# A change to a kernel

A Trainium2 kernel in Tile for eight cores. Each change is traced through the code before it is run; then its result is given, and at the end why.

## The reference

~~~python
import jax, jax.numpy as jnp
from jax import lax
import numpy as np
D_MODEL = 1024
BATCH = 1
SEQ = 512
DEPTH = 2
CHUNK = 128
SGU_GROUPS = 8
SGU_WIDTH = D_MODEL
SGU_GROUP_DIM = SGU_WIDTH // SGU_GROUPS
SB_HEADS = 8
SB_HEAD_DIM = 128
SB_WIDTH = SB_HEADS * SB_HEAD_DIM
Q_BLOCK = 128
D_FF = 4 * D_MODEL
CONV_WIDTH = 3
N_MOD = 6
EPS = 1e-6
IN_COLS = 2 * SGU_WIDTH + 3 * SB_WIDTH + 2 * D_MODEL
kernel_name = "hybrid_sgu_stickbreaking_convffn_trunk"
def _rmsnorm(x, g):
    xf = x.astype(jnp.float32)
    y = xf * lax.rsqrt(jnp.mean(xf * xf, axis=-1, keepdims=True) + EPS)
    return (y * g.astype(jnp.float32)).astype(x.dtype)
def _layernorm(x, g):
    xf = x.astype(jnp.float32)
    mu = jnp.mean(xf, axis=-1, keepdims=True)
    var = jnp.mean(jnp.square(xf - mu), axis=-1, keepdims=True)
    return ((xf - mu) * lax.rsqrt(var + EPS) * g.astype(jnp.float32)).astype(x.dtype)
def _modulate(h, shift, scale):
    return h * (1.0 + scale[:, None, :]) + shift[:, None, :]
def _chunked_sgu(u, v, g_sgu, w_spatial, b_spatial):
    b, s, _ = v.shape
    vn = _layernorm(v, g_sgu)
    vc = vn.reshape(b, s // CHUNK, CHUNK, SGU_GROUPS, SGU_GROUP_DIM)
    causal = jnp.tril(jnp.ones((CHUNK, CHUNK), dtype=bool))
    w_masked = jnp.where(causal[None], w_spatial, 0.0).astype(v.dtype)
    f = jnp.einsum('gts,bcsgd->bctgd', w_masked, vc)
    f = f + jnp.transpose(b_spatial, (1, 0)).astype(v.dtype)[None, None, :, :, None]
    return u * f.reshape(b, s, SGU_WIDTH)
def _stick_breaking_attention(q, k, v):
    b, h, s, dh = q.shape
    nb = s // Q_BLOCK
    scale = SB_HEAD_DIM ** -0.5
    qf = q.astype(jnp.float32) * scale
    kf = k.astype(jnp.float32)
    vf = v.astype(jnp.float32)
    outs = []
    for i in range(nb):
        kv_len = (i + 1) * Q_BLOCK
        qb = qf[:, :, i * Q_BLOCK:kv_len]
        z = jnp.einsum('bhqd,bhkd->bhqk', qb, kf[:, :, :kv_len])
        q_pos = i * Q_BLOCK + jnp.arange(Q_BLOCK)
        mask = jnp.arange(kv_len)[None, :] < q_pos[:, None]
        log_1m_beta = jnp.where(mask, jax.nn.log_sigmoid(-z), 0.0)
        suffix = lax.cumsum(log_1m_beta, axis=3, reverse=True)
        attn = jnp.exp(jnp.where(mask, z + suffix, -jnp.inf))
        outs.append(jnp.einsum('bhqk,bhkd->bhqd', attn, vf[:, :, :kv_len]))
    out = jnp.concatenate(outs, axis=2)
    out = jnp.transpose(out, (0, 2, 1, 3)).reshape(b, s, h * dh)
    return out.astype(v.dtype)
def _token_mixer(h, w_in, g_sgu, w_spatial, b_spatial, w_a_out, w_b_out, w_o):
    b, s, _ = h.shape
    proj = h @ w_in
    split_at = np.cumsum([SGU_WIDTH, SGU_WIDTH, SB_WIDTH, SB_WIDTH, SB_WIDTH, D_MODEL])
    u_a, v_a, q_b, k_b, v_b, gate_a, gate_b = jnp.split(proj, split_at, axis=-1)
    y_a = _chunked_sgu(jax.nn.gelu(u_a, approximate=False), jax.nn.gelu(v_a, approximate=False),
                       g_sgu, w_spatial, b_spatial) @ w_a_out
    to_heads = lambda t: jnp.transpose(t.reshape(b, s, SB_HEADS, SB_HEAD_DIM), (0, 2, 1, 3))
    y_b = _stick_breaking_attention(to_heads(q_b), to_heads(k_b), to_heads(v_b)) @ w_b_out
    merged = jax.nn.sigmoid(gate_a) * y_a + jax.nn.sigmoid(gate_b) * y_b
    return merged @ w_o
def _conv_ffn(h, w_up, conv_w, conv_b, w_down):
    s = h.shape[1]
    up = h @ w_up
    up_p = jnp.pad(up, ((0, 0), (CONV_WIDTH - 1, 0), (0, 0)))
    conv = conv_b[None, None, :]
    for kk in range(CONV_WIDTH):
        conv = conv + conv_w[kk][None, None, :] * up_p[:, kk:kk + s, :]
    a, bval = jnp.split(conv, 2, axis=-1)
    return (jax.nn.gelu(a, approximate=True) * bval) @ w_down
def setup_float32(seed: int = 0) -> dict:
    key = jax.random.key(0)
    ks = jax.random.split(key, 20)
    L, D = DEPTH, D_MODEL
    nrm = lambda k, shape, sc: jax.random.normal(k, shape, jnp.float32) * sc
    return {
        "x": nrm(ks[0], (BATCH, SEQ, D), 1.0),
        "c": nrm(ks[1], (BATCH, D), 1.0),
        "w_ada": nrm(ks[2], (L, D, N_MOD * D), 0.1 * D ** -0.5),
        "b_ada": nrm(ks[3], (L, N_MOD * D), 0.05),
        "g_pre_mix": 1.0 + nrm(ks[4], (L, D), 0.05),
        "g_post_mix": 1.0 + nrm(ks[5], (L, D), 0.05),
        "g_pre_ffn": 1.0 + nrm(ks[6], (L, D), 0.05),
        "g_post_ffn": 1.0 + nrm(ks[7], (L, D), 0.05),
        "w_in": nrm(ks[8], (L, D, IN_COLS), D ** -0.5),
        "g_sgu": 1.0 + nrm(ks[9], (L, SGU_WIDTH), 0.05),
        "w_spatial": nrm(ks[10], (L, SGU_GROUPS, CHUNK, CHUNK), CHUNK ** -0.5),
        "b_spatial": 1.0 + nrm(ks[11], (L, SGU_GROUPS, CHUNK), 0.1),
        "w_a_out": nrm(ks[12], (L, SGU_WIDTH, D), SGU_WIDTH ** -0.5),
        "w_b_out": nrm(ks[13], (L, SB_WIDTH, D), SB_WIDTH ** -0.5),
        "w_o": nrm(ks[14], (L, D, D), D ** -0.5),
        "w_up": nrm(ks[15], (L, D, 2 * D_FF), D ** -0.5),
        "conv_w": nrm(ks[16], (L, CONV_WIDTH, 2 * D_FF), CONV_WIDTH ** -0.5),
        "conv_b": nrm(ks[17], (L, 2 * D_FF), 0.02),
        "w_down": nrm(ks[18], (L, D_FF, D), D_FF ** -0.5),
    }
def reference_float32(x, c, w_ada, b_ada, g_pre_mix, g_post_mix, g_pre_ffn, g_post_ffn,
              w_in, g_sgu, w_spatial, b_spatial, w_a_out, w_b_out, w_o,
              w_up, conv_w, conv_b, w_down):
    c_act = jax.nn.silu(c)
    for l in range(DEPTH):
        mod = c_act @ w_ada[l] + b_ada[l]
        shift_m, scale_m, gate_m, shift_f, scale_f, gate_f = jnp.split(mod, N_MOD, axis=-1)
        h = _modulate(_rmsnorm(x, g_pre_mix[l]), shift_m, scale_m)
        y = _token_mixer(h, w_in[l], g_sgu[l], w_spatial[l], b_spatial[l],
                         w_a_out[l], w_b_out[l], w_o[l])
        x = x + (1.0 + gate_m)[:, None, :] * _rmsnorm(y, g_post_mix[l])
        h = _modulate(_rmsnorm(x, g_pre_ffn[l]), shift_f, scale_f)
        y = _conv_ffn(h, w_up[l], conv_w[l], conv_b[l], w_down[l])
        x = x + (1.0 + gate_f)[:, None, :] * _rmsnorm(y, g_post_ffn[l])
    return x
_drawn_inputs = setup_float32
def setup_float32(seed=0):
    import zlib
    import numpy as np
    out = dict(_drawn_inputs(seed))
    spreads = {}
    factors = {}
    for name, (base, spread) in spreads.items():
        noise = np.random.default_rng([zlib.crc32(name.encode()), seed]).standard_normal(out[name].shape)
        drawn = base * np.exp(spread * noise) if base else spread * noise
        out[name] = __import__('jax').numpy.asarray(drawn.astype(out[name].dtype))
    for name, factor in factors.items():
        out[name] = (out[name] * factor).astype(out[name].dtype)
    return out
def setup_inputs():
    return {k: jnp.asarray(v).astype(jnp.bfloat16) for k, v in setup_float32(0).items()}
def reference(**inputs):
    out = reference_float32(**{k: v.astype(jnp.float32) for k, v in inputs.items()})
    return jax.tree.map(lambda v: v.astype(jnp.bfloat16), out)
~~~

## The kernel

This version passes the check below. Parts that the changes do not touch are left out, as marked.

~~~python
from contextlib import ExitStack
import numpy as np
import ml_dtypes
import concourse.bass as bass
from concourse import mybir
C3 = ("core_a", "core_b", "hbm")
AF = mybir.ActivationFunctionType
ALU = mybir.AluOpType
BF = mybir.dt.bfloat16
F32 = mybir.dt.float32
I32 = mybir.dt.int32
EPS = 1e-6
GROUPS = [list(range(8))]
NOSYNC = mybir.DependencyInfo(mybir.DependencyClass.NoSync, mybir.DependencyReason.DATA)
SYNC = mybir.DependencyInfo(mybir.DependencyClass.Sync, mybir.DependencyReason.DATA)
def input_shard_spec():
    return {
        "w_a_out": (None, None, C3),
        "w_b_out": (None, None, C3),
        "w_o": (None, C3, None),
        "w_down": (None, C3, None),
        "w_spatial": (None, C3, None, None),
        "b_spatial": (None, C3, None),
        "g_sgu": (None, C3),
    }
# ... lines 26 to 40 left out
def kernel(tc, ins, outs):
    nc = tc.nc
    pid = nc.sync.partition_id()
    V, S, P, T = nc.vector, nc.scalar, nc.gpsimd, nc.tensor
    with (
# ... lines 46 to 48 left out
        tc.tile_pool(name="drm", bufs=1, space=bass.MemoryType.DRAM) as dp,
# ... lines 50 to 52 left out
    ):
        loads, depth, gate = [], [6], []
        def ld(out, in_):
            d = nc.sync.dma_start(out=out, in_=in_)
            if len(loads) >= depth[0]:
                tc.add_manual_dep(d.ins, loads[-depth[0]].ins.name, SYNC, reason="load depth")
            if gate:
                tc.add_manual_dep(d.ins, gate.pop().ins.name, SYNC, reason="load gate")
            loads.append(d)
            return d
        gathered = {n + str(l): xp.tile([128, 8, nt], F32, name=f"e_{n}{l}")
                    for l in range(2) for n, nt in (("a0", 2), ("a1", 4))}
        hmix, hffn, ufa, ata = ([xp.tile([128, 8, 256], BF, name=f"{n}{h}") for h in range(2)]
                                for n in ("hmix", "hffn", "ufa", "ata"))
        stall = [xp.tile([128, 8, 4], F32, name=f"sta{h}") for h in range(2)]
        rcm = [xp.tile([128, 2, 1024], BF, name=f"rcm{h}") for h in range(2)]
        oall = [dp.tile([8, 32, 1024], BF, name=f"oall{h}") for h in range(2)]
        landing = [*gathered.values(), *hmix, *hffn, *ufa, *ata, *stall, *rcm, *oall]
        cc = everything.enter_context(tc.collective(replica_groups=GROUPS, shared_outs=[t[:] for t in landing], sems=34))
        sems = iter(cc.sems)
        def exchange(out, in_, pattern, acquire, a2a=False):
            s = next(sems)
            inc = cc.remote_dma_broadcast_einops(out, in_, remote_sem=s, **{"rearrange" if a2a else "repeat": pattern})
            cc.wait_inc(s, inc, acquire=[acquire])
        ctab = nc.inline_tensor(_const_table(), name="ctab")
        cst = wp.tile([128, 128 * 8 + 16], BF, name="cst")
        crow = wp.tile([128, 8], BF, name="crow")
        ld(crow[:], ins["c"][0].rearrange("(p k) -> p k", k=8))
        ada0, ada1 = [None, None], [None, None]
        def load_ada0(l):
            ada0[l] = wp.tile([128, 8, 256], BF, name=f"ada0_{l}", tag="ada0")
            src = ins["w_ada"][l, :, 0:2048].rearrange("(p k) (r c) -> p k r c", k=8, r=8)
            ld(ada0[l][:], src[:, :, bass.ds(pid, 1), :].rearrange("p k r c -> p k (r c)"))
        def load_ada1(l):
            ada1[l] = wp.tile([128, 8, 512], BF, name=f"ada1_{l}", tag="ada1")
            src = ins["w_ada"][l, :, 2048:6144].rearrange("(p k) (r c) -> p k r c", k=8, r=8)
            for h in range(2):
                ld(ada1[l][:, 4 * h:4 * h + 4], src[:, 4 * h:4 * h + 4, bass.ds(pid, 1), :].rearrange("p k r c -> p k (r c)"))
        load_ada0(0)
        x0 = wp.tile([32, 2, 1024], BF, name="x0")
# ... lines 93 to 97 left out
        rows = wp.tile([64, 128], BF, name="rows")
        rows2 = wp.tile([128, 128], BF, name="rows2")
        cvr = wp.tile([16, 512], BF, name="cvr")
        wsp = wp.tile([128, 2, 128], BF, name="wsp")
        bsp = wp.tile([128, 2, 128], BF, name="bsp")
        nc.sync.dma_start(out=rows2[0:96, :], in_=ins["b_ada"].rearrange("l (k c) -> (l k) c", c=128))
        for v, nm, q in ((0, "g_pre_mix", nc.scalar), (1, "g_post_mix", nc.scalar), (2, "g_pre_ffn", nc.gpsimd), (3, "g_post_ffn", nc.gpsimd)):
            q.dma_start(out=rows[16 * v:16 * v + 16, :], in_=ins[nm].rearrange("l (k c) -> (l k) c", c=128))
        S.preload_act_table_set("gelu_and_others")
        kon = wp.tile([128, 2], F32, name="kon")
# ... lines 108 to 110 left out
        win = [wp.tile([128, 8, 7, 128], BF, name=f"win{l}", tag=f"win{l}") for l in range(2)]
        wao = [wp.tile([128, 8, 128], BF, name=f"wao{l}") for l in range(2)]
        wbo = [wp.tile([128, 8, 128], BF, name=f"wbo{l}") for l in range(2)]
        woo = [wp.tile([128, 1024], BF, name=f"woo{l}") for l in range(2)]
        wup = [wp.tile([128, 8, 2, 512], BF, name="wup0"), None]
        wdn = [wp.tile([128, 4, 1024], BF, name=f"wdn{l}") for l in range(2)]
        def load_win(l):
            v = ins["w_in"][l].rearrange("(k p) (s r c) -> p k s r c", p=128, s=7, r=8)
            for s in (1, 4, 0, 5, 6, 2, 3):
                ld(win[l][:, :, s], v[:, :, s, bass.ds(pid, 1), :].rearrange("p k r c -> p k (r c)"))
        def load_mix(l):
            ld(wao[l][:], ins["w_a_out"][l].rearrange("(k p) n -> p k n", p=128))
            ld(wbo[l][:], ins["w_b_out"][l].rearrange("(k p) n -> p k n", p=128))
            ld(woo[l][:], ins["w_o"][l])
        def load_ffn(l):
            if l == 1:
                wup[1] = wp.tile([128, 8, 2, 512], BF, name="wup1", tag="win0")
            v = ins["w_up"][l].rearrange("(k p) (s r c) -> p k s r c", p=128, s=2, r=8)
            for k in range(0, 8, 2):
                for s in range(2):
                    ld(wup[l][:, k:k + 2, s], v[:, k:k + 2, s, bass.ds(pid, 1), :].rearrange("p k r c -> p k (r c)"))
            for j in range(0, 4, 2):
                ld(wdn[l][:, j:j + 2], ins["w_down"][l].rearrange("(j p) n -> p j n", p=128)[:, j:j + 2])
        depth[0] = 2
        load_win(0)
        nc.sync.dma_start(out=bsp[:], in_=ins["b_spatial"].rearrange("l o t -> o l t").broadcast_to([128, 2, 128]))
        nc.sync.dma_start(out=cvr[0:12, :], in_=ins["conv_w"].rearrange("l kk (s r f) -> (l kk s) r f", s=2, r=8)[
            :, bass.ds(pid, 1)].rearrange("a r f -> a (r f)"))
        nc.sync.dma_start(out=cvr[12:16, :], in_=ins["conv_b"].rearrange("l (s r f) -> (l s) r f", s=2, r=8)[
            :, bass.ds(pid, 1)].rearrange("a r f -> a (r f)"))
        load_ada1(0)
        load_mix(0)
        load_ffn(0)
        rT = wp.tile([128, 64], F32, name="rT")
        rT2 = wp.tile([128, 98], F32, name="rT2")
        cvT = wp.tile([128, 16, 4], F32, name="cvT")
        wst = wp.tile([128, 2, 128], BF, name="wst")
        def small_first():
            pr2 = psm.tile([128, 98], F32, name="pr2", tag="ps")
            T.matmul(pr2[:], rows2[0:98, :], cst[0:98, 0:98], start=True, stop=True)
            V.tensor_copy(rT2[:], pr2[:])
            pr = psm.tile([128, 64], F32, name="pr", tag="ps")
            T.matmul(pr[:], rows[:], cst[0:64, 0:64], start=True, stop=True)
            V.tensor_copy(rT[:], pr[:])
        def small_wsp():
            pw = psm.tile([128, 2, 128], F32, name="pw", tag="ps")
            for l in range(2):
                T.matmul(pw[:, l], wsp[:, l], ident, start=True, stop=True)
            V.tensor_tensor(wst[:], pw[:], lower.unsqueeze(1).broadcast_to([128, 2, 128]), ALU.mult)
        def small_conv():
            pc = psm.tile([128, 4, 16], F32, name="pc", tag="ps")
            for j in range(4):
                T.matmul(pc[:, j], cvr[:, j * 128:j * 128 + 128], cst[0:16, 0:16], start=True, stop=True)
            V.tensor_copy(cvT[:], pc[:].rearrange("p j i -> p i j"))
        def gvec(v, l):
            return rT[:, (v * 2 + l) * 8:(v * 2 + l) * 8 + 8]
        def convw(l, kk):
            o = (l * 3 + kk) * 2
            return cvT[:, o:o + 2].rearrange("p s j -> p (s j)")
        def convb(l):
            return cvT[:, 12 + 2 * l:14 + 2 * l].rearrange("p s j -> p (s j)")
        cth = wp.tile([128, 8], F32, name="cth")
        S.activation(cth[:], crow[:], AF.Tanh, scale=0.5)
        csg = wp.tile([128, 8], F32, name="csg")
        V.tensor_scalar(csg[:], cth[:], 0.5, 0.5, ALU.mult, ALU.add)
        cact = wp.tile([128, 8], BF, name="cact")
        V.tensor_tensor(cact[:], csg[:], crow[:], ALU.mult)
        raw = {}
        def ada_send(l, piece):
            w, nt = (ada0[l], 2) if piece == 0 else (ada1[l], 4)
            name = f"a{piece}{l}"
            ps = psm.tile([128, nt], F32, name="ps_" + name, tag="ps")
            for j in range(nt):
                for k in range(8):
                    T.matmul(ps[:, j:j + 1], w[:, k, j * 128:j * 128 + 128], cact[:, k:k + 1],
                             start=k == 0, stop=k == 7)
            mine = xp.tile([128, nt], F32, name="m_" + name)
            V.tensor_copy(mine[:], ps[:])
            every = gathered[name]
            exchange(every[:], mine[:], "R p j -> S p R j", every[:])
            raw[l, piece] = every[:].rearrange("p r j -> p (r j)")
        mixA, mixB, mixG, ffnA, ffnB, ffnG = ([None, None] for _ in range(6))
        def scale_of(l, raw, off, v, name):
            t0 = wp.tile([128, 8], F32, name=name + "0")
            t1 = wp.tile([128, 8], F32, name=name)
            V.scalar_tensor_tensor(t0[:], raw[0], 1.0, rT2[:, l * 48 + off:l * 48 + off + 8], ALU.add, ALU.add)
            V.tensor_tensor(t1[:], t0[:], gvec(v, l), ALU.mult)
            return t1
        def shift_of(l, raw, off, name):
            t1 = wp.tile([128, 8], F32, name=name)
            V.tensor_tensor(t1[:], raw[0], rT2[:, l * 48 + off:l * 48 + off + 8], ALU.add)
            return t1
        def ada_first(l):
            e = raw[l, 0]
            mixB[l] = shift_of(l, [e[:, 0:8]], 0, f"mixB{l}")
            mixA[l] = scale_of(l, [e[:, 8:16]], 8, 0, f"mixA{l}")
        def ada_second(l):
            e = raw[l, 1]
            mixG[l] = scale_of(l, [e[:, 0:8]], 16, 1, f"mixG{l}")
            ffnB[l] = shift_of(l, [e[:, 8:16]], 24, f"ffnB{l}")
            ffnA[l] = scale_of(l, [e[:, 16:24]], 32, 2, f"ffnA{l}")
            ffnG[l] = scale_of(l, [e[:, 24:32]], 40, 3, f"ffnG{l}")
        xT = [wp.tile([128, 8, 2, 16], F32, name=f"xT{h}") for h in range(2)]
        ada_send(0, 0)
        px = [psm.tile([128, 8, 32], F32, name="px", tag="ps") for h in range(2)]
# ... lines 216 to 218 left out
        def rsqrt(v, n, tag):
            y = wk.tile([128, n], F32, name="ry" + tag, tag="ry" + tag)
            a = wk.tile([128, n], F32, name="ra" + tag, tag="ra" + tag)
            q = wk.tile([128, n], F32, name="rq" + tag, tag="rq" + tag)
            k3 = (5 / 16) ** (1 / 3)
            V.tensor_scalar(y[:].bitcast(I32), v[:].bitcast(I32), -0.5, float(0x5F3759DF), ALU.mult, ALU.add)
            V.scalar_tensor_tensor(a[:], y[:], -k3, y[:], ALU.mult, ALU.mult)
            V.tensor_tensor(a[:], a[:], v[:], ALU.mult)
            V.scalar_tensor_tensor(q[:], a[:], 21 / 16 / k3 ** 2, a[:], ALU.add, ALU.mult)
            V.scalar_tensor_tensor(q[:], q[:], 35 / 16 / k3, a[:], ALU.add, ALU.mult)
            V.scalar_tensor_tensor(y[:], q[:], 35 / 16, y[:], ALU.add, ALU.mult)
            return y
        def square(src):
            sq = wk.tile([128, 8, 32], BF, name="sq", tag="sq")
            S.activation(sq[:].rearrange("p k (c t) -> p k c t", c=2), src, AF.Square)
            return sq
        def mean_sq(sq):
            ps = psm.tile([128, 32], F32, name="pms", tag="ps")
            for k in range(8):
                T.matmul(ps[:], oned, sq[:, k], start=k == 0, stop=False)
            T.matmul(ps[:], epsb, neg1[0:2, 0:32], start=False, stop=True)
            return ps
        def bk(vec):
            return vec[:].unsqueeze(2).broadcast_to([128, 8, 32])
        def bt(r):
            return r[:].unsqueeze(1).broadcast_to([128, 8, 32])
        def flat(t):
            return t[:].rearrange("p k c t -> p k (c t)")
        hsend = [xp.tile([128, 8, 32], BF, name=f"hs{h}") for h in range(2)]
        stin = [xp.tile([128, 4], F32, name=f"sti{h}") for h in range(2)]
        ufs = [xp.tile([128, 256], BF, name=f"ufs{h}") for h in range(2)]
        ats = [xp.tile([128, 256], BF, name=f"ats{h}") for h in range(2)]
        pts = [xp.tile([128, 2, 1024], BF, name=f"pts{h}") for h in range(2)]
        kT = [wp.tile([128, 512], BF, name=f"kT{l}") for l in range(2)]
        vb = [wp.tile([128, 4, 128], BF, name=f"vb{l}") for l in range(2)]
        halo = [wp.tile([128, 8, 2], F32, name=f"halo{l}") for l in range(2)]
        def section(w, h, out):
            for k in range(8):
                T.matmul(out, w(k), hmix[h][:, k], start=k == 0, stop=k == 7)
        table = [""]
        def use_table(name):
            if table[0] != name:
                table[0] = name
                if name == "nle":
                    S.preload_act_table_set("natural_log_exp_and_others")
        class Half:
            def __init__(self, l, h):
                self.l, self.h = l, h
            def ag(self, dst, src, pattern):
                out = dst[:].rearrange("p k (r t) -> p k r t", r=8) if "k" in pattern else dst[:]
                exchange(out, src[:], pattern, dst[:])
            def a2a(self, dst, src):
                exchange(dst[:], src[:], "R (S t) c f -> S (R t) c f", dst[:], a2a=True)
            def N0(self):
                h = self.h
                self.sq = square(px[h][:].rearrange("p k (t c) -> p k c t", c=2))
                V.tensor_copy(xT[h][:], px[h][:].rearrange("p k (t c) -> p k c t", c=2))
                r = rsqrt(mean_sq(self.sq), 32, "n")
                self.xa = wk.tile([128, 8, 32], F32, name="xa", tag="xa")
                V.tensor_tensor(self.xa[:], flat(xT[h]), bt(r), ALU.mult)
            def N00(self):
                self.times(bk(mixA[0]), mixB[0], hmix)
            def times(self, factor, B, dst):
                h, xa = self.h, self.xa
                V.tensor_tensor(xa[:], xa[:], factor, ALU.mult)
                V.tensor_tensor(hsend[h][:].rearrange("p k (t c) -> p k c t", c=2),
                                xa[:].rearrange("p k (c t) -> p k c t", c=2),
                                B[:].unsqueeze(2).unsqueeze(3).broadcast_to([128, 8, 2, 16]), ALU.add)
                self.ag(dst[h], hsend[h], "R p k t -> S p k R t")
            def N1(self):
                self.ms = mean_sq(self.sq)
            def N2(self):
                self.times(bt(rsqrt(self.ms, 32, "n")), mixB[self.l], hmix)
            def WvP(self):
                h, W = self.h, win[self.l]
                self.pv = []
                for c in range(2):
                    pv = psm.tile([128, 2, 128], F32, name="pv", tag="ps")
                    for k in range(8):
                        T.matmul(pv[:], hmix[h][:, k, c * 128:c * 128 + 128], W[:, k, 1:5:3], start=k == 0, stop=k == 7)
                    self.pv.append(pv)
            def WvE(self):
                l, h = self.l, self.h
                use_table("gelu")
                vg = self.vg = wk.tile([128, 2, 128], F32, name="vg", tag="vg")
                jk = wk.tile([128, 128], BF, name="jk", tag="jk", bufs=1)
                for c in range(2):
                    pv = self.pv[c]
                    S.activation(vg[:, c], pv[:, 0], AF.Gelu, accum_out=stin[h][:, 2 * c:2 * c + 1])
                    V.tensor_copy(vb[l][:, 2 * h + c], pv[:, 1])
                    V.scalar_tensor_tensor(jk[:], vg[:, c], 1.0, vg[:, c], ALU.mult, ALU.mult,
                                           accum_out=stin[h][:, 2 * c + 1:2 * c + 2])
                self.ag(stall[h], stin[h], "R p f -> S p R f")
            def WuP(self):
                W = win[self.l]
                self.pu = psm.tile([128, 256], F32, name="pu", tag="ps")
                section(lambda k: W[:, k, 0], self.h, self.pu[:])
            def WuE(self):
                use_table("gelu")
                ug = self.ug = wk.tile([128, 256], BF, name="ug", tag="ug")
                S.activation(ug[:], self.pu[:], AF.Gelu)
            def WgP(self, g):
                W = win[self.l]
                if g == 0:
                    self.pg = []
                self.pg.append(psm.tile([128, 256], F32, name="pg", tag="ps"))
                section(lambda k: W[:, k, 5 + g], self.h, self.pg[g][:])
            def WgE(self):
                use_table("gelu")
                th = self.th = wk.tile([128, 2, 256], F32, name="th", tag="th")
                for g in range(2):
                    S.activation(th[:, g], self.pg[g][:], AF.Tanh, scale=0.5)
            def Wg0(self):
                self.WgP(0)
            def Wg1(self):
                self.WgP(1)
            def Wv(self):
                self.WvP()
                self.WvE()
            def Wu(self):
                self.WuP()
                self.WuE()
            def Wg(self):
                self.WgP(0)
                self.WgP(1)
                self.WgE()
            def Wqk(self):
                l, W, h = self.l, win[self.l], self.h
                pq = psm.tile([128, 256], F32, name="pq", tag="ps")
                pk = psm.tile([128, 256], F32, name="pk", tag="ps")
                qT = self.qT = wk.tile([128, 256], BF, name="qT", tag="qT")
                section(lambda k: W[:, k, 2], h, pq[:])
                section(lambda k: W[:, k, 3], h, pk[:])
                S.activation(qT[:], pq[:], AF.Copy, scale=128.0 ** -0.5)
                V.tensor_copy(kT[l][:, 256 * h:256 * h + 256], pk[:])
            def LNs(self):
                h, vg = self.h, self.vg
                ss = wk.tile([128, 2, 2], F32, name="ss", tag="ss")
                V.tensor_reduce(ss[:].rearrange("p a b -> p (a b)"), stall[h][:].rearrange("p r f -> p f r"),
                                axis=mybir.AxisListType.X, op=ALU.add)
                mu = wk.tile([128, 2], F32, name="mu", tag="mu")
                V.tensor_scalar(mu[:], ss[:, :, 0], 1.0 / 1024, None, ALU.mult)
                m2 = wk.tile([128, 2], F32, name="m2", tag="m2")
                V.tensor_tensor(m2[:], mu[:], mu[:], ALU.mult)
                var = wk.tile([128, 2], F32, name="var", tag="var")
                V.scalar_tensor_tensor(var[:], ss[:, :, 1], 1.0 / 1024, m2[:], ALU.mult, ALU.subtract)
                V.tensor_scalar(var[:], var[:], EPS, EPS, ALU.add, ALU.max)
                rs = wk.tile([128, 2], F32, name="rs", tag="rs")
                P.tensor_tensor(rs[:], var[:], kon[:], ALU.pow)
                vn = self.vn = wk.tile([128, 2, 128], BF, name="vn", tag="vn")
                for c in range(2):
                    V.tensor_scalar(vn[:, c], vg[:, c], mu[:, c:c + 1], rs[:, c:c + 1], ALU.subtract, ALU.mult)
            def LNf(self):
                l, h, vn = self.l, self.h, self.vn
                pf = psm.tile([128, 2, 128], F32, name="pf", tag="ps")
                for c in range(2):
                    T.matmul(pf[:, c], vn[:, c], wst[:, l], start=True, stop=True)
                ff = wk.tile([128, 2, 128], BF, name="ff", tag="ff")
                V.scalar_tensor_tensor(ff[:], pf[:], rT2[:, 96 + l:97 + l],
                                       bsp[:, l].unsqueeze(1).broadcast_to([128, 2, 128]), ALU.mult, ALU.add)
                V.tensor_tensor(ufs[h][:], ff[:].rearrange("p a b -> p (a b)"), self.ug[:], ALU.mult)
                self.ag(ufa[h], ufs[h], "R p f -> S p R f")
            def Z1(self):
# ... lines 382 to 393 left out
                for gi, g in order:
                    n = sum(slot[j][2] for j in g)
                    z = self.pz[gi] = psm.tile([128, n], F32, name=f"z{gi}", tag="ps")
                    for j in g:
                        _, o, w = slot[j]
                        T.matmul(z[:, o:o + w], kT[l][:, j * 128:j * 128 + 128], self.qT[:, qlo[j]:256],
                                 start=j == g[0], stop=False, skip_group_check=True)
                self.order = order
            def Z1e(self):
                h, slot, order = self.h, self.slot, self.order
                use_table("nle")
                zcs = {}
                for gi, g in order:
                    n = sum(slot[j][2] for j in g)
                    zc = zcs[gi] = wk.tile([128, n], F32, name="zc", tag=f"zc{gi}")
                    V.tensor_scalar(zc[:], self.pz[gi][:], 30.0, None, ALU.min)
                    S.activation(zc[:], zc[:], AF.Exp)
                    S.activation(zc[:], zc[:], AF.Ln, bias=1.0)
                for gi, g in order:
                    n = sum(slot[j][2] for j in g)
                    sp = self.spl[gi] = wk.tile([128, n], BF, name="sp", tag=f"sp{gi}")
                    V.tensor_tensor(sp[:], zcs[gi][:], self.pz[gi][:], ALU.max)
                    for j in g:
                        if j >= 2 * h:
                            o = slot[j][1]
                            V.tensor_tensor(sp[:, o:o + 128], sp[:, o:o + 128], m01, ALU.mult)
            def Z2(self):
# ... lines 421 to 423 left out
                for gi, g in reversed(list(enumerate(self.groups))):
# ... lines 425 to 438 left out
                    at = self.att[gi] = wk.tile([128, n], BF, name="at", tag=f"at{gi}")
                    S.activation(at[:], z[:], AF.Exp)
            def Z3(self):
                l, h, nb, slot, qlo = self.l, self.h, self.nb, self.slot, self.qlo
                pav = psm.tile([128, 256], F32, name="pav", tag="ps")
                for j in range(nb):
                    gi, o, w = slot[j]
                    T.matmul(pav[:, qlo[j]:256], vb[l][:, j], self.att[gi][:, o:o + w],
                             start=j == 0, stop=j == nb - 1, skip_group_check=True)
                S.activation(ats[h][:], pav[:], AF.Copy)
                self.ag(ata[h], ats[h], "R p f -> S p R f")
            def Y(self):
                l, h, th = self.l, self.h, self.th
                for g, (w, act) in enumerate(((wao[l], ufa[h]), (wbo[l], ata[h]))):
                    py = psm.tile([128, 256], F32, name="py", tag="ps")
                    for r in range(8):
                        T.matmul(py[:], w[:, r], act[:, r], start=r == 0, stop=r == 7)
                    V.scalar_tensor_tensor(th[:, g], th[:, g], 1.0, py[:], ALU.add, ALU.mult)
                mg = self.mg = wk.tile([128, 256], BF, name="mg", tag="mg")
                V.tensor_tensor(mg[:], th[:, 0], th[:, 1], ALU.add)
            def partials(self, mms, scale, dst, on_act):
                h = self.h
                for c in range(2):
                    for n in range(2):
                        pp = psm.tile([128, 512], F32, name="pp", tag="ps")
                        last = mms(pp, c, n)
                        if c == 0 and n == 0:
                            self.first_pp = last
                        o = pts[h][:, c, n * 512:n * 512 + 512]
                        if 2 * c + n in on_act:
                            S.activation(o, pp[:], AF.Copy, scale=scale)
                        else:
                            V.tensor_scalar(o, pp[:], scale, None, ALU.mult)
                self.a2a(dst[h], pts[h])
            def WO(self):
                mgv = self.mg[:].rearrange("p (i c) -> p c i", c=2)
                self.partials(lambda pp, c, n: T.matmul(pp[:], mgv[:, c], woo[self.l][:, n * 512:n * 512 + 512], start=True, stop=True),
                              0.5, rcm, (0, 1, 2))
            def R0(self, recv, G):
                yp = psm.tile([128, 8, 2, 16], F32, name="yp", tag="ps")
                for k in range(8):
                    for c in range(2):
                        T.matmul(yp[:, k, c], recv[:, c, k * 128:k * 128 + 128], s16, start=True, stop=True)
                self.sqy = square(yp[:])
                yg = self.yg = wk.tile([128, 8, 32], F32, name="yg", tag="yg")
                V.tensor_tensor(yg[:], flat(yp), bk(G), ALU.mult)
            def R1p(self):
                self.ms = mean_sq(self.sqy)
            def R1d(self, A):
                h, yg = self.h, self.yg
                r = rsqrt(self.ms, 32, "n")
                V.tensor_tensor(yg[:], yg[:], bt(r), ALU.mult)
                V.tensor_tensor(flat(xT[h]), flat(xT[h]), yg[:], ALU.add)
                if A is not None:
                    sq = square(xT[h][:])
                    xa = wk.tile([128, 8, 32], F32, name="xa", tag="xa")
                    P.tensor_tensor(xa[:], flat(xT[h]), bk(A), ALU.mult)
                    return sq, xa
            def M0(self):
                self.R0(rcm[self.h], mixG[self.l])
            def M1p(self):
                self.R1p()
            def M1d(self):
                self.sq, self.xa = self.R1d(ffnA[self.l])
            def M2p(self):
                self.ms = mean_sq(self.sq)
            def M2d(self):
                self.times(bt(rsqrt(self.ms, 32, "n")), ffnB[self.l], hffn)
            def corr0(self):
                l = self.l
                corr = self.corr = wk.tile([128, 8, 2], F32, name="corr", tag="corr")
                cw = wk.tile([128, 8], F32, name="cw", tag="cw")
                V.tensor_tensor(corr[:, :, 1], convw(l, 0), halo[l][:, :, 1], ALU.mult)
                V.tensor_tensor(cw[:], convw(l, 1), halo[l][:, :, 1], ALU.mult)
                V.tensor_tensor(corr[:, :, 0], convw(l, 0), halo[l][:, :, 0], ALU.mult)
                V.tensor_tensor(corr[:, :, 0], corr[:, :, 0], cw[:], ALU.add)
            def up(self, j, s):
                l, h = self.l, self.h
                i = s * 4 + j
                pu = psm.tile([128, 256], F32, name="pup", tag="ps")
                for k in range(8):
                    T.matmul(pu[:], wup[l][:, k, s, j * 128:j * 128 + 128], hffn[h][:, k], start=k == 0, stop=k == 7)
                return pu, i, convw(l, 0)[:, i:i + 1], convw(l, 1)[:, i:i + 1], convw(l, 2)[:, i:i + 1], convb(l)[:, i:i + 1]
            def seam(self, i, y, u):
                if self.h == 0:
                    V.tensor_copy(halo[self.l][:, i], u[:, 254:256])
                else:
                    V.tensor_tensor(y[:, 0:2], y[:, 0:2], self.corr[:, i], ALU.add)
            def Ua(self, j):
                use_table("apx")
                if j == 0:
                    self.act = wk.tile([128, 4, 256], BF, name="act", tag="act")
                    if self.h == 1:
                        self.corr0()
                u, i, w0, w1, w2, wb = self.up(j, 0)
                y = self.y0 = wk.tile([128, 256], F32, name="cy0", tag="cy0")
                S.activation(y[:], u[:], AF.Identity, bias=wb, scale=w2)
                V.scalar_tensor_tensor(y[:, 1:256], u[:, 0:255], w1, y[:, 1:256], ALU.mult, ALU.add)
                V.scalar_tensor_tensor(y[:, 2:256], u[:, 0:254], w0, y[:, 2:256], ALU.mult, ALU.add)
                self.seam(i, y, u)
            def Ub(self, j):
                use_table("apx")
                u, i, w0, w1, w2, wb = self.up(j, 1)
                y = wk.tile([128, 256], F32, name="cy1", tag="cy1")
                t1 = wk.tile([128, 256], F32, name="ct1", tag="ct1")
                ga = wk.tile([128, 256], BF, name="ga", tag="ga")
# ... lines 545 to 549 left out
                P.tensor_tensor(y[:, 1:256], y[:, 1:256], t1[:, 1:256], ALU.add)
                self.y1, self.ga, self.j = y, ga, j
            def Um(self):
                V.tensor_tensor(self.act[:, self.j], self.ga[:], self.y1[:], ALU.mult)
            def D(self):
                av = self.act[:].rearrange("p j (i c) -> p j c i", c=2)
                def mms(pp, c, n):
                    for j in range(4):
                        m = T.matmul(pp[:], av[:, j, c], wdn[self.l][:, j, n * 512:n * 512 + 512], start=j == 0, stop=j == 3)
                    return m
                self.partials(mms, 1.0, rcm, (0, 2))
            def F0(self):
                self.R0(rcm[self.h], ffnG[self.l])
            def F1p(self):
                self.R1p()
            def F1d(self):
                out = self.R1d(None if self.l == 1 else mixA[1])
                if out is not None:
                    nxt = a2 if self.h == 0 else b2
                    nxt.sq, nxt.xa = out
            def O(self):
                h = self.h
                xo = wk.tile([128, 8, 32], BF, name="xo", tag="xo")
                V.tensor_copy(xo[:].rearrange("p k (t c) -> p k c t", c=2), xT[h][:])
                orow = xp.tile([32, 1024], BF, name=f"orow{h}")
                for n in range(2):
                    po = psm.tile([32, 512], F32, name="po", tag="ps")
# ... lines 577 to 586 left out
        def step(half, name):
            if name[0] == "U" and name[-1].isdigit():
                if name[1] in "ab":
                    getattr(half, name[:2])(int(name[2]))
                else:
                    half.Ua(int(name[1]))
                    half.Ub(int(name[1]))
            else:
                getattr(half, name)()
        def run(steps, la, lb):
            for st in steps.split():
                who, name = st.split(".")
                if who in "ab":
                    step(la if who == "a" else lb, name)
                elif who in "AB":
                    step(a2 if who == "A" else b2, name)
                else:
                    extra[name]()
        def loads1():
            load_ada0(1)
            load_ada1(1)
            load_win(1)
            load_mix(1)
# ... lines 610 to 620 left out
        run("a.N0 x.ada0f a.N00 b.N0 b.N00 x.wsp a.Wv a.Wu a.Wg a.LNs a.Wqk b.WuP a.LNf a.Z1 a.Z1e b.WvP a.Z2 b.Wg0 a.Z3 b.Wg1 "
            "b.WvE b.WuE b.WgE b.Wqk b.LNs a.Y b.Z1 a.WO x.ada0s x.conv b.LNf b.Z1e x.ada0d b.Z2 b.Z3 x.loads1 a.M0 a.M1p a.M1d b.Y b.WO a.M2p a.M2d "
            "x.ffn1 b.M0 b.M1p b.M1d a.U0 b.M2p a.Um a.U1 b.M2d a.Um a.U2 a.Um a.U3 a.Um x.ada1s b.U0 a.D b.Um b.U1 x.ada1d b.Um "
            "a.F0 a.F1p b.U2 a.F1d b.Um A.N1 b.U3 A.N2 b.Um b.D", a, b)
        run("A.Wv A.Wu b.F0 b.F1p A.Wg b.F1d A.LNs A.Wqk B.N1 A.LNf A.Z1 B.N2 A.Z1e A.Z2 A.Z3 B.WvP B.WuP B.WvE B.WuE B.Wg A.Y B.LNs B.Wqk A.WO B.LNf B.Z1 B.Z1e B.Z2 "
            "A.M0 A.M1p A.M1d B.Z3 A.M2p A.M2d B.Y B.WO "
            "B.M0 B.M1p B.M1d A.U0 B.M2p A.Um A.U1 B.M2d A.Um A.U2 A.Um A.U3 A.Um B.U0 A.D B.Um B.U1 B.Um "
            "A.F0 A.F1p B.U2 A.F1d B.Um A.O B.U3 B.Um B.D B.F0 B.F1p B.F1d B.O", a, b)
~~~

## The check

Each version is built for the chip and then run in the instruction-level simulator with its race detector on. The run must end, and the outputs must be finite and agree with the reference within bounds. A version can fail by a data race, a semaphore race, a deadlock, NaN or inf, wrong values, a read of memory that it has not written, or a refusal by the build. The simulator fills memory that was never written with NaN and refuses most reads of bytes that still belong to an earlier tile. Tile gives a tile its slot at its first write; tiles of one tag take their slots in the order in which the code first writes them, while other ready work may be reordered; a deadlock over slots is found when the kernel is built.

## Change 1, to the kernel above

~~~diff
--- before.py
+++ after.py
@@ -117,10 +117,13 @@
         def load_win(l):
             v = ins["w_in"][l].rearrange("(k p) (s r c) -> p k s r c", p=128, s=7, r=8)
             for s in (1, 4, 0, 5, 6, 2, 3):
-                ld(win[l][:, :, s], v[:, :, s, bass.ds(pid, 1), :].rearrange("p k r c -> p k (r c)"))
+                for k in ((0, 8),) if l == 0 else ((0, 4), (4, 8)):
+                    ks = slice(*k)
+                    ld(win[l][:, ks, s], v[:, ks, s, bass.ds(pid, 1), :].rearrange("p k r c -> p k (r c)"))
         def load_mix(l):
-            ld(wao[l][:], ins["w_a_out"][l].rearrange("(k p) n -> p k n", p=128))
-            ld(wbo[l][:], ins["w_b_out"][l].rearrange("(k p) n -> p k n", p=128))
+            for w, nm in ((wao, "w_a_out"), (wbo, "w_b_out")):
+                for k in (slice(0, 4), slice(4, 8)):
+                    ld(w[l][:, k], ins[nm][l].rearrange("(k p) n -> p k n", p=128)[:, k])
             ld(woo[l][:], ins["w_o"][l])
         def load_ffn(l):
             if l == 1:
@@ -132,15 +135,6 @@
             for j in range(0, 4, 2):
                 ld(wdn[l][:, j:j + 2], ins["w_down"][l].rearrange("(j p) n -> p j n", p=128)[:, j:j + 2])
         depth[0] = 2
-        load_win(0)
-        nc.sync.dma_start(out=bsp[:], in_=ins["b_spatial"].rearrange("l o t -> o l t").broadcast_to([128, 2, 128]))
-        nc.sync.dma_start(out=cvr[0:12, :], in_=ins["conv_w"].rearrange("l kk (s r f) -> (l kk s) r f", s=2, r=8)[
-            :, bass.ds(pid, 1)].rearrange("a r f -> a (r f)"))
-        nc.sync.dma_start(out=cvr[12:16, :], in_=ins["conv_b"].rearrange("l (s r f) -> (l s) r f", s=2, r=8)[
-            :, bass.ds(pid, 1)].rearrange("a r f -> a (r f)"))
-        load_ada1(0)
-        load_mix(0)
-        load_ffn(0)
         rT = wp.tile([128, 64], F32, name="rT")
         rT2 = wp.tile([128, 98], F32, name="rT2")
         cvT = wp.tile([128, 16, 4], F32, name="cvT")
@@ -175,7 +169,7 @@
         V.tensor_scalar(csg[:], cth[:], 0.5, 0.5, ALU.mult, ALU.add)
         cact = wp.tile([128, 8], BF, name="cact")
         V.tensor_tensor(cact[:], csg[:], crow[:], ALU.mult)
-        raw = {}
+        raw, started = {}, []
         def ada_send(l, piece):
             w, nt = (ada0[l], 2) if piece == 0 else (ada1[l], 4)
             name = f"a{piece}{l}"
@@ -185,7 +179,7 @@
                     T.matmul(ps[:, j:j + 1], w[:, k, j * 128:j * 128 + 128], cact[:, k:k + 1],
                              start=k == 0, stop=k == 7)
             mine = xp.tile([128, nt], F32, name="m_" + name)
-            V.tensor_copy(mine[:], ps[:])
+            started.append(V.tensor_copy(mine[:], ps[:]))
             every = gathered[name]
             exchange(every[:], mine[:], "R p j -> S p R j", every[:])
             raw[l, piece] = every[:].rearrange("p r j -> p (r j)")
@@ -212,6 +206,16 @@
             ffnG[l] = scale_of(l, [e[:, 24:32]], 40, 3, f"ffnG{l}")
         xT = [wp.tile([128, 8, 2, 16], F32, name=f"xT{h}") for h in range(2)]
         ada_send(0, 0)
+        gate.append(started[0])
+        load_win(0)
+        nc.sync.dma_start(out=bsp[:], in_=ins["b_spatial"].rearrange("l o t -> o l t").broadcast_to([128, 2, 128]))
+        nc.sync.dma_start(out=cvr[0:12, :], in_=ins["conv_w"].rearrange("l kk (s r f) -> (l kk s) r f", s=2, r=8)[
+            :, bass.ds(pid, 1)].rearrange("a r f -> a (r f)"))
+        nc.sync.dma_start(out=cvr[12:16, :], in_=ins["conv_b"].rearrange("l (s r f) -> (l s) r f", s=2, r=8)[
+            :, bass.ds(pid, 1)].rearrange("a r f -> a (r f)"))
+        load_ada1(0)
+        load_mix(0)
+        load_ffn(0)
         px = [psm.tile([128, 8, 32], F32, name="px", tag="ps") for h in range(2)]
         for h in range(2):
             for k in range(8):
@@ -261,6 +265,9 @@
                 table[0] = name
                 if name == "nle":
                     S.preload_act_table_set("natural_log_exp_and_others")
+        taps = [wp.tile([128, 256], F32, name=f"tap{i}") for i in range(2)]
+        for t in taps:
+            P.memset(t[:, 0:1], 0.0)
         class Half:
             def __init__(self, l, h):
                 self.l, self.h = l, h
@@ -399,20 +406,22 @@
                         T.matmul(z[:, o:o + w], kT[l][:, j * 128:j * 128 + 128], self.qT[:, qlo[j]:256],
                                  start=j == g[0], stop=False, skip_group_check=True)
                 self.order = order
+            def Z1m(self):
+                self.zc = {}
+                for gi, g in self.order:
+                    zc = self.zc[gi] = wk.tile([128, sum(self.slot[j][2] for j in g)], F32, name="zc", tag=f"zc{gi}")
+                    V.tensor_scalar(zc[:], self.pz[gi][:], 30.0, None, ALU.min)
             def Z1e(self):
-                h, slot, order = self.h, self.slot, self.order
                 use_table("nle")
-                zcs = {}
-                for gi, g in order:
-                    n = sum(slot[j][2] for j in g)
-                    zc = zcs[gi] = wk.tile([128, n], F32, name="zc", tag=f"zc{gi}")
-                    V.tensor_scalar(zc[:], self.pz[gi][:], 30.0, None, ALU.min)
+                for gi, g in self.order:
+                    zc = self.zc[gi]
                     S.activation(zc[:], zc[:], AF.Exp)
                     S.activation(zc[:], zc[:], AF.Ln, bias=1.0)
-                for gi, g in order:
-                    n = sum(slot[j][2] for j in g)
-                    sp = self.spl[gi] = wk.tile([128, n], BF, name="sp", tag=f"sp{gi}")
-                    V.tensor_tensor(sp[:], zcs[gi][:], self.pz[gi][:], ALU.max)
+            def Z1x(self):
+                h, slot = self.h, self.slot
+                for gi, g in self.order:
+                    sp = self.spl[gi] = wk.tile([128, sum(slot[j][2] for j in g)], BF, name="sp", tag=f"sp{gi}")
+                    V.tensor_tensor(sp[:], self.zc[gi][:], self.pz[gi][:], ALU.max)
                     for j in g:
                         if j >= 2 * h:
                             o = slot[j][1]
@@ -447,33 +456,36 @@
                              start=j == 0, stop=j == nb - 1, skip_group_check=True)
                 S.activation(ats[h][:], pav[:], AF.Copy)
                 self.ag(ata[h], ats[h], "R p f -> S p R f")
+            def Yg(self, g, w, act):
+                py = psm.tile([128, 256], F32, name="py", tag="ps")
+                for r in range(8):
+                    T.matmul(py[:], w[:, r], act[:, r], start=r == 0, stop=r == 7)
+                V.scalar_tensor_tensor(self.th[:, g], self.th[:, g], 1.0, py[:], ALU.add, ALU.mult)
+            def Y0(self):
+                self.Yg(0, wao[self.l], ufa[self.h])
+            def Y1(self):
+                self.Yg(1, wbo[self.l], ata[self.h])
+                mg = self.mg = wk.tile([128, 256], BF, name="mg", tag="mg")
+                V.tensor_tensor(mg[:], self.th[:, 0], self.th[:, 1], ALU.add)
             def Y(self):
-                l, h, th = self.l, self.h, self.th
-                for g, (w, act) in enumerate(((wao[l], ufa[h]), (wbo[l], ata[h]))):
-                    py = psm.tile([128, 256], F32, name="py", tag="ps")
-                    for r in range(8):
-                        T.matmul(py[:], w[:, r], act[:, r], start=r == 0, stop=r == 7)
-                    V.scalar_tensor_tensor(th[:, g], th[:, g], 1.0, py[:], ALU.add, ALU.mult)
-                mg = self.mg = wk.tile([128, 256], BF, name="mg", tag="mg")
-                V.tensor_tensor(mg[:], th[:, 0], th[:, 1], ALU.add)
-            def partials(self, mms, scale, dst, on_act):
+                self.Y0()
+                self.Y1()
+            def evac(self, pps, scale, on_act):
                 h = self.h
-                for c in range(2):
-                    for n in range(2):
-                        pp = psm.tile([128, 512], F32, name="pp", tag="ps")
-                        last = mms(pp, c, n)
-                        if c == 0 and n == 0:
-                            self.first_pp = last
-                        o = pts[h][:, c, n * 512:n * 512 + 512]
-                        if 2 * c + n in on_act:
-                            S.activation(o, pp[:], AF.Copy, scale=scale)
-                        else:
-                            V.tensor_scalar(o, pp[:], scale, None, ALU.mult)
-                self.a2a(dst[h], pts[h])
+                for i, pp in enumerate(pps):
+                    o = pts[h][:, i // 2, (i % 2) * 512:(i % 2) * 512 + 512]
+                    if i in on_act:
+                        S.activation(o, pp[:], AF.Copy, scale=scale)
+                    else:
+                        V.tensor_scalar(o, pp[:], scale, None, ALU.mult)
+                self.a2a(rcm[h], pts[h])
             def WO(self):
                 mgv = self.mg[:].rearrange("p (i c) -> p c i", c=2)
-                self.partials(lambda pp, c, n: T.matmul(pp[:], mgv[:, c], woo[self.l][:, n * 512:n * 512 + 512], start=True, stop=True),
-                              0.5, rcm, (0, 1, 2))
+                pps = [psm.tile([128, 512], F32, name="pp", tag="ps") for _ in range(4)]
+                for i, pp in enumerate(pps):
+                    n = i % 2
+                    T.matmul(pp[:], mgv[:, i // 2], woo[self.l][:, n * 512:n * 512 + 512], start=True, stop=True)
+                self.evac(pps, 0.5, (0, 2))
             def R0(self, recv, G):
                 yp = psm.tile([128, 8, 2, 16], F32, name="yp", tag="ps")
                 for k in range(8):
@@ -517,7 +529,7 @@
                 i = s * 4 + j
                 pu = psm.tile([128, 256], F32, name="pup", tag="ps")
                 for k in range(8):
-                    T.matmul(pu[:], wup[l][:, k, s, j * 128:j * 128 + 128], hffn[h][:, k], start=k == 0, stop=k == 7)
+                    self.last_up = T.matmul(pu[:], wup[l][:, k, s, j * 128:j * 128 + 128], hffn[h][:, k], start=k == 0, stop=k == 7)
                 return pu, i, convw(l, 0)[:, i:i + 1], convw(l, 1)[:, i:i + 1], convw(l, 2)[:, i:i + 1], convb(l)[:, i:i + 1]
             def seam(self, i, y, u):
                 if self.h == 0:
@@ -540,24 +552,30 @@
                 use_table("apx")
                 u, i, w0, w1, w2, wb = self.up(j, 1)
                 y = wk.tile([128, 256], F32, name="cy1", tag="cy1")
-                t1 = wk.tile([128, 256], F32, name="ct1", tag="ct1")
+                yb = wk.tile([128, 256], BF, name="cyb", tag="cyb")
+                t1 = taps[j % 2]
                 ga = wk.tile([128, 256], BF, name="ga", tag="ga")
                 S.activation(y[:], u[:], AF.Identity, bias=wb, scale=w2)
                 S.activation(t1[:, 1:256], u[:, 0:255], AF.Copy, scale=w1)
                 S.activation(ga[:], self.y0[:], AF.Gelu_apprx_tanh)
                 V.scalar_tensor_tensor(y[:, 2:256], u[:, 0:254], w0, y[:, 2:256], ALU.mult, ALU.add)
                 self.seam(i, y, u)
-                P.tensor_tensor(y[:, 1:256], y[:, 1:256], t1[:, 1:256], ALU.add)
+                P.tensor_tensor(yb[:], y[:], t1[:], ALU.add)
                 self.y1, self.ga, self.j = y, ga, j
             def Um(self):
                 V.tensor_tensor(self.act[:, self.j], self.ga[:], self.y1[:], ALU.mult)
-            def D(self):
+            def down(self, j):
                 av = self.act[:].rearrange("p j (i c) -> p j c i", c=2)
-                def mms(pp, c, n):
-                    for j in range(4):
-                        m = T.matmul(pp[:], av[:, j, c], wdn[self.l][:, j, n * 512:n * 512 + 512], start=j == 0, stop=j == 3)
-                    return m
-                self.partials(mms, 1.0, rcm, (0, 2))
+                for i, pp in enumerate(self.pps):
+                    n = i % 2
+                    T.matmul(pp[:], av[:, j, i // 2], wdn[self.l][:, j, n * 512:n * 512 + 512], start=j == 0, stop=j == 3)
+            def D0(self):
+                self.pps = [psm.tile([128, 512], F32, name="pp", tag="ps") for _ in range(4)]
+                for j in range(3):
+                    self.down(j)
+            def D1(self):
+                self.down(3)
+                self.evac(self.pps, 1.0, (0, 2))
             def F0(self):
                 self.R0(rcm[self.h], ffnG[self.l])
             def F1p(self):
@@ -603,6 +621,7 @@
                 else:
                     extra[name]()
         def loads1():
+            gate.append(a.last_up)
             load_ada0(1)
             load_ada1(1)
             load_win(1)
@@ -618,11 +637,11 @@
             "ada1s": lambda: (ada_send(1, 0), ada_send(1, 1)),
             "ada1d": lambda: (ada_first(1), ada_second(1)),
         }
-        run("a.N0 x.ada0f a.N00 b.N0 b.N00 x.wsp a.Wv a.Wu a.Wg a.LNs a.Wqk b.WuP a.LNf a.Z1 a.Z1e b.WvP a.Z2 b.Wg0 a.Z3 b.Wg1 "
-            "b.WvE b.WuE b.WgE b.Wqk b.LNs a.Y b.Z1 a.WO x.ada0s x.conv b.LNf b.Z1e x.ada0d b.Z2 b.Z3 x.loads1 a.M0 a.M1p a.M1d b.Y b.WO a.M2p a.M2d "
-            "x.ffn1 b.M0 b.M1p b.M1d a.U0 b.M2p a.Um a.U1 b.M2d a.Um a.U2 a.Um a.U3 a.Um x.ada1s b.U0 a.D b.Um b.U1 x.ada1d b.Um "
-            "a.F0 a.F1p b.U2 a.F1d b.Um A.N1 b.U3 A.N2 b.Um b.D", a, b)
-        run("A.Wv A.Wu b.F0 b.F1p A.Wg b.F1d A.LNs A.Wqk B.N1 A.LNf A.Z1 B.N2 A.Z1e A.Z2 A.Z3 B.WvP B.WuP B.WvE B.WuE B.Wg A.Y B.LNs B.Wqk A.WO B.LNf B.Z1 B.Z1e B.Z2 "
-            "A.M0 A.M1p A.M1d B.Z3 A.M2p A.M2d B.Y B.WO "
-            "B.M0 B.M1p B.M1d A.U0 B.M2p A.Um A.U1 B.M2d A.Um A.U2 A.Um A.U3 A.Um B.U0 A.D B.Um B.U1 B.Um "
-            "A.F0 A.F1p B.U2 A.F1d B.Um A.O B.U3 B.Um B.D B.F0 B.F1p B.F1d B.O", a, b)
+        run("a.N0 x.ada0f a.N00 b.N0 b.N00 x.wsp a.Wv a.Wu a.Wg a.LNs a.Wqk b.WuP a.LNf a.Z1 a.Z1m a.Z1e a.Z1x b.WvP a.Z2 b.Wg0 a.Z3 b.Wg1 "
+            "b.WvE b.WuE b.WgE b.Wqk x.ada0s b.Z1 a.Y b.Z1m a.WO b.Z1e b.LNs b.Z1x x.conv b.LNf x.ada0d a.M0 a.M1p b.Z2 a.M1d b.Z3 b.Y0 a.M2p a.M2d b.Y1 b.WO "
+            "a.Ua0 x.loads1 x.ffn1 a.Ub0 a.Ua1 a.Um b.M0 b.M1p b.M1d a.Ub1 a.Ua2 a.Um a.Ub2 b.M2p b.M2d a.Ua3 a.Um a.Ub3 a.D0 a.Um a.D1 x.ada1s "
+            "b.Ua0 b.Ub0 b.Ua1 b.Um x.ada1d a.F0 a.F1p a.F1d b.Ub1 b.Ua2 b.Um b.Ub2 A.N1 A.N2 b.Ua3 b.Um b.Ub3 b.D0 b.Um b.D1", a, b)
+        run("A.Wv A.Wu b.F0 b.F1p b.F1d A.Wg A.LNs A.Wqk A.Z1 A.Z1m A.Z1e A.LNf B.N1 A.Z1x B.N2 A.Z2 A.Z3 "
+            "B.WvP B.WvE B.WuP A.Y B.WuE B.Wg0 A.WO B.Wg1 B.WgE B.LNs B.Wqk B.Z1 B.Z1m B.Z1e A.M0 A.M1p B.Z1x B.LNf A.M1d B.Z2 B.Z3 B.Y0 A.M2p A.M2d B.Y1 B.WO "
+            "A.Ua0 A.Ub0 A.Ua1 A.Um B.M0 B.M1p B.M1d A.Ub1 A.Ua2 A.Um A.Ub2 B.M2p B.M2d A.Ua3 A.Um A.Ub3 A.D0 A.Um A.D1 "
+            "B.Ua0 B.Ub0 B.Ua1 B.Um A.F0 A.F1p A.F1d B.Ub1 B.Ua2 B.Um B.Ub2 A.O B.Ua3 B.Um B.Ub3 B.D0 B.Um B.D1 B.F0 B.F1p B.F1d B.O", a, b)
~~~

### Trace

1. The hunks, in order.
 - load_win / load_mix: `win[1]`, `wao` and `wbo` are loaded in two k halves instead of whole.
 - The layer-0 loads (`load_win(0)`, bsp, cvr, `load_ada1(0)`, `load_mix(0)`, `load_ffn(0)`) move below `ada_send(0, 0)`, behind `gate.append(started[0])`.
 - `raw, started = {}, []`; `ada_send` records its tensor_copy.
 - New `taps`: two [128, 256] F32 tiles, column 0 memset on P.
 - `Z1e` is split into `Z1m` (min into zc), `Z1e` (Exp, Ln) and `Z1x` (max, mask); tags `zc{gi}` and `sp{gi}` are kept.
 - `Y` is split into `Y0` and `Y1`. `partials` is replaced by `evac`. `WO` takes four PSUM tiles first.
 - `up` records `self.last_up`.
 - `Ub`: new tile `yb` (BF, tag cyb); `t1` comes from `taps`; the P add changes its operands.
 - `D` is split into `D0` (j = 0..2) and `D1` (j = 3, evacuation).
 - `loads1` gets a gate on `a.last_up`; both schedules are rewritten.

2. Load splits. For l = 1 the pieces are `slice(0, 4)` and `slice(4, 8)` for each s, together k = 0..7. For l = 0 the single piece is (0, 8). `wao` and `wbo` get 0..3 and 4..7. Every byte is still written once.

3. Moved loads: does any reader come before its writer? `bsp` is read in `LNf`, `cvr` in `small_conv`, `ada1[0]` in x.ada0s, `win[0]` in `WvP`; all are traced later than the new position. `gate` and the loader functions are defined above it. The gated DMA waits for `V.tensor_copy(mine[:], ps[:])`, which needs `ada0[0]` and `cact`, and both come from DMAs issued earlier. The wait points backwards, so there is no cycle.

4. The gate in `loads1`. `a.last_up` is read when x.loads1 runs, just after `a.Ua0`, so it holds the last matmul of up(0, 0). That matmul needs `hffn[0]` (sent by a.M2d) and `wup[0]` (loaded at the start). Neither waits for a load of layer 1. `gate.pop()` is taken by the first `ld` of `load_ada0(1)`. x.ffn1 follows, and `wup[1]` takes the win0 tag after the last `win[0]` reader, b.Wqk, which stands earlier. This closes.

5. The removed `partials` also set `self.first_pp`. Does anything read it? No printed line does. The lines after `load_mix(1)`, where ffn1 is defined, are left out, so nothing is concluded from them.

6. Z split. `Z1m` fills `self.zc[gi]` for each (gi, g) in `self.order`, `Z1e` runs Exp and Ln in place, and `Z1x` takes the max with `self.pz[gi]`. The schedule has `a.Z1 a.Z1m a.Z1e a.Z1x`, later `b.Z1 ... b.Z1m ... b.Z1e ... b.Z1x`, and likewise A and B; Z2 always follows Z1x. a.Z1x comes before b.Z1m, so the shared zc tags do not cross. The values are the old ones: softplus of min(z, 30), then max with z.

7. Y, WO, evac. Y0 and Y1 give the old two products, and `mg` is formed in Y1 after both. In WO, i = 0..3 maps to c = i // 2 and n = i % 2: i = 0 is (0, 0), i = 1 is (0, 1), i = 3 is (1, 1). The output slice of `pts` uses the same pair. Legal PSUM sources are kept, since S and V may read PSUM.
 PSUM slots: can four pp tiles starve? At a.WO the long-lived tiles are b's z tiles. Half b has four key blocks; if their widths are 256, 256, 256 and 128, the 896 columns need two banks, because a matmul output stays in one 2 KiB bank. With pp that is six, plus one py. The Trainium skill's PSUM page gives eight banks. The pool line and the Z1 grouping are left out. Each pp is freed by evac, which needs only S and V, so no pp holder waits for a later slot.

8. D split. The a half runs `a.Ua0, a.Ub0, a.Ua1, a.Um, a.Ub1, a.Ua2, a.Um, a.Ub2, a.Ua3, a.Um, a.Ub3, a.D0, a.Um, a.D1`. The first Um sees `self.j` = 0, the second 1, the third 2. D0 reads act[:, 0..2], all written. The last Um writes act[:, 3], and D1 reads it with stop = True. Each pp keeps its own bank open with start at j = 0, so no other group clears its bits. `Ub0` reads `self.y0` from Ua0 before Ua1 rebinds it; Ub1 reads Ua1's. The b half has the same order.

9. Taps. `P.memset(t[:, 0:1], 0.0)` writes column 0, and `S.activation(t1[:, 1:256], u[:, 0:255], AF.Copy, scale=w1)` writes 1..255. The P add reads all 256 columns of `t1` and `y`; `y` is fully written by the Identity activation. No NaN is read. P touches only SBUF here, as GpSimd must. `taps[j % 2]` is reused at j = 2, and Tile orders that write behind the P read at j = 0.

10. Where does the P result go? Before: `P.tensor_tensor(y[:, 1:256], y[:, 1:256], t1[:, 1:256], ALU.add)`, in place, so `y` became the full three-tap convolution. After: `P.tensor_tensor(yb[:], y[:], t1[:], ALU.add)`; the sum lands in `yb`. The next line is still `self.y1, self.ga, self.j = y, ga, j`. `Um` then computes `self.ga[:] * self.y1[:]`. Does any line read `yb`? In the printed code the add is its only use, and it is a local of `Ub`, which ends there. So `Um` multiplies by `y`, which holds w2·u[t] + bias, w0·u[t-2] and, after seam, the halo terms for columns 0 and 1 of half b. The term w1·u[t-1] is missing for t = 1..255.

11. Does this hold on every trip? For j = 0, 1, 2, 3, in both halves and both layers, `self.y1` is `y`; no trip uses `yb`. There is also no race: Um reads `y` and P reads `y`, both after V's writes, and the result is the same in any order.

12. Size. `conv_w` is drawn with spread 1/sqrt(3) for each of the three taps, so the missing tap carries about a third of the variance of `bval`. The FFN output is then about 0.82 correlated with the right one, and `_rmsnorm` rescales it without repairing its direction. The relative error of the FFN branch is around 0.6. It is added to x twice with gain near 1, far above bf16 rounding. The values stay finite.

13. The remaining schedule. x.ada0d precedes a.M0 (mixG) and a.M1d (ffnA). x.ada1d precedes a.F1d (mixA[1]) and A.N2 (mixB[1]). b.Ua0 runs corr0 after a.Ub3, so the halo is complete. A.N1 follows a.F1d, and B.N1 follows b.F1d. The number of exchanges per half is unchanged, so the 34 semaphores still suffice. Step names parse: `Ua0` goes to `half.Ua(0)`, while `D0`, `Y1` and `Z1m` go through getattr.

14. Weighing. The lost middle tap of the gate-multiplied half is certain on every schedule and needs no unseen line. A missing `first_pp` in unseen lines would stop the build earlier, but no printed line supports it. The expected outcome is a run that builds and ends with finite outputs that miss the reference, because `yb` is written and `self.y1` still names `y`.

Verdict before the run: it gives wrong values (chance of passing: 3 in 100).

### Result

The version gave wrong values.

~~~text
AssertionError: relative error 4.769172e-01 > 2e-2
assert 0.47691722613189036 < 0.02
~~~

## Trying a fix

Step 10 of the trace found this fault. The message's relative error of 4.769172e-01 against the bound 2e-2 is that step's missing w1 tap: `yb` receives the sum while `self.y1` keeps `y`. A repair can hand `yb` to `Um` through `self.y1`.

~~~diff
--- before.py
+++ after.py
@@ -562,5 +562,5 @@
                 self.seam(i, y, u)
                 P.tensor_tensor(yb[:], y[:], t1[:], ALU.add)
-                self.y1, self.ga, self.j = y, ga, j
+                self.y1, self.ga, self.j = yb, ga, j
             def Um(self):
                 V.tensor_tensor(self.act[:, self.j], self.ga[:], self.y1[:], ALU.mult)
~~~

With `self.y1` bound to `yb`, `Um` multiplies `ga` by all three taps for every j. Each `Um` still precedes the next `Ub` of either half, so the names and the `cyb` slot are not overtaken. New risk: `yb` is rounded to bf16 before the product, roughly 0.2 percent per element, well under 2e-2. The build already passed with every tile allocated, so space is unchanged. A smaller error hidden behind 0.4769 remains possible but is not seen. Chance of passing: 91 in 100.

The patched version passed the check.

The run confirms that binding `self.y1` to `yb` is enough for this check; the patched version was not run on a chip. The patch cures the fault and gives up no part of the change. `Um` now waits for the add on P, as the data requires. The other hunks passed together, and no run tested one alone. `Ub` is the one place to mend.

## Why change 1 failed

The rule comes from the code: the consumer must name the tile that holds the result. Before the change, the add on P wrote back into `y`, so `self.y1 = y` named the finished sum. Once the output moved to `yb`, that assignment had to move with it. A chip would compute the same wrong numbers from the failing version, since the dataflow itself omits the term; that is not run.

The trace in hindsight. The forecast before the first run was right. Step 10 decided it, and step 11 rightly extends it to all four j, both halves and both layers.

Step 12's "around 0.6" is for the FFN branch alone: a correlation of sqrt(2/3), about 0.82, gives sqrt(2 − 1.63), about 0.61. The check's figure is for the whole output, so the two agree in kind.

Step 7's PSUM count rested on assumed widths and left-out lines, and step 5 left `first_pp` open. The patched version shares both places with the failing one and differs only in the one assignment, so its pass shows them harmless to this check.

To carry over. When a change turns an in-place update into a write to a new tile, follow every later use of the old name, including attributes such as `self.y1` set a line below, and confirm that the new tile has a reader.
